# A change to a kernel

A Trainium2 kernel in raw Bass. Each change is traced through the code before it is run; then its result is given, and at the end why.

## The inputs

From the reference program:

~~~python
D_MODEL = 1024
BATCH = 1
SEQ = 2048
DEPTH = 2
DEC_BATCH = 8
DEC_SEQ = 4
PAST_LEN = 4096
PAGE_SIZE = 128
N_MIXERS = 2
N_A = (DEPTH + 1) // 2
N_B = DEPTH // 2
D_PLE = 256
EPS = 1e-6
D_RNN = D_MODEL
N_LRU_BLOCKS = 8
LRU_BLOCK = D_RNN // N_LRU_BLOCKS
CONV_W = 4
LRU_C = 8.0
HEAD_DIM = 64
N_HEADS = D_MODEL // HEAD_DIM
N_KV = N_HEADS // 4
GROUP = N_HEADS // N_KV
Q_W = N_HEADS * HEAD_DIM
KV_W = N_KV * HEAD_DIM
D_ATT = Q_W
WINDOW = 128
BLOCK = 128
ALIBI_MAX = 8.0
NEG_INF = -1e30
kernel_name = 'hybrid_rglru_swa_sink_decoder_step'
_drawn_inputs = setup_inputs
def setup_inputs(seed: int = 0) -> dict:
    key = jax.random.key(seed)
    ks = jax.random.split(key, 26)
    def nrm(k, shape, scale):
        return jax.random.normal(k, shape, jnp.float32) * scale
    a0 = jax.random.uniform(ks[20], (N_A, D_RNN), jnp.float32, 0.9, 0.999)
    s0 = a0 ** (1.0 / LRU_C)
    return {
        'x_prompt': nrm(ks[0], (BATCH, SEQ, D_MODEL), 1.0),
        'x_sample': nrm(ks[1], (DEC_BATCH, DEC_SEQ, D_MODEL), 1.0),
        'p_prompt': nrm(ks[2], (DEPTH, BATCH, SEQ, D_PLE), 1.0),
        'p_sample': nrm(ks[3], (DEPTH, DEC_BATCH, DEC_SEQ, D_PLE), 1.0),
        'state_lru_h': nrm(ks[4], (N_A, DEC_BATCH, D_RNN), 0.5),
        'state_conv': nrm(ks[5], (N_A, DEC_BATCH, CONV_W - 1, D_RNN), 1.0),
        'cache_k': nrm(ks[6], (N_B, DEC_BATCH, WINDOW, N_KV, HEAD_DIM), 1.0),
        'cache_v': nrm(ks[7], (N_B, DEC_BATCH, WINDOW, N_KV, HEAD_DIM), 1.0),
        'norm_g': 1.0 + nrm(ks[8], (DEPTH, D_MODEL), 0.02),
        'final_norm_g': 1.0 + nrm(ks[9], (D_MODEL,), 0.02),
        'ple_norm_g': 1.0 + nrm(ks[10], (DEPTH, D_MODEL), 0.02),
        'w_ple_gate': nrm(ks[11], (DEPTH, D_MODEL, D_MODEL), D_MODEL ** -0.5),
        'w_ple_proj': nrm(ks[12], (DEPTH, D_PLE, D_MODEL), D_PLE ** -0.5),
        'w_in_a': nrm(ks[13], (N_A, D_MODEL, 2 * D_RNN), D_MODEL ** -0.5),
        'conv_w_a': nrm(ks[14], (N_A, CONV_W, D_RNN), CONV_W ** -0.5),
        'conv_b_a': nrm(ks[15], (N_A, D_RNN), 0.01),
        'w_rgate': nrm(ks[16], (N_A, N_LRU_BLOCKS, LRU_BLOCK, LRU_BLOCK), LRU_BLOCK ** -0.5),
        'b_rgate': nrm(ks[17], (N_A, D_RNN), 0.01),
        'w_igate': nrm(ks[18], (N_A, N_LRU_BLOCKS, LRU_BLOCK, LRU_BLOCK), LRU_BLOCK ** -0.5),
        'b_igate': nrm(ks[19], (N_A, D_RNN), 0.01),
        'lru_lambda': jnp.log(s0) - jnp.log1p(-s0),
        'w_out_a': nrm(ks[21], (N_A, D_RNN, D_MODEL), D_RNN ** -0.5),
        'w_in_b': nrm(ks[22], (N_B, D_MODEL, Q_W + 2 * KV_W + D_ATT), D_MODEL ** -0.5),
        'sinks': nrm(ks[23], (N_B, N_HEADS), 0.5),
        'w_out_b': nrm(ks[24], (N_B, D_ATT, D_MODEL), D_ATT ** -0.5),
    }
def setup_inputs(seed=0):
    import zlib
    import numpy as np
    out = dict(_drawn_inputs(seed))
    spreads = {}
    factors = {'final_norm_g': 8.11, 'ple_norm_g': 29.313, 'b_rgate': 8.0, 'b_igate': 8.0, 'sinks': 7.054}
    for name, (base, spread) in spreads.items():
        noise = np.random.default_rng([zlib.crc32(name.encode()), seed]).standard_normal(out[name].shape)
        drawn = base * np.exp(spread * noise) if base else spread * noise
        out[name] = jnp.asarray(drawn.astype(out[name].dtype))
    for name, factor in factors.items():
        out[name] = (out[name] * factor).astype(out[name].dtype)
    return out
~~~

## The kernel

This version passes the check below. Parts that the changes do not touch are left out, as marked.

~~~python
from contextlib import ExitStack
import concourse.bass as bass
from concourse import mybir
F32 = mybir.dt.float32
F32R = mybir.dt.float32r
ALU = mybir.AluOpType
ACT = mybir.ActivationFunctionType
AX_X = mybir.AxisListType.X
D = 1024
KT = D // 128
SEQ = 2048
GROUPS = 4
TP = SEQ // GROUPS
NSEQ, ST = 8, 4
SG = NSEQ // GROUPS
TS = SG * ST
T = TP + TS
C = T // 2
TB = C - TS
TAPS = 4
PREV = TAPS - 1
SEG = PREV + ST
PAD = 2
FLAT = TP + PAD + SG * SEG
XBW = FLAT + PREV
S0 = TP + PAD
NH, HD, NKV = 16, 64, 4
WIN = 128
BLK = 128
NB = TP // BLK
NU = NB * NKV
SW = WIN + ST
EPS = 1e-6
MASKED = 1e33
ORDER = [("X", 0), ("X", 1), ("X", 2)]
# ... lines 36 to 40 left out
Z0 = len(ORDER)
for _m in range(KT):
    ORDER += [("Z", _m), ("P", _m)]
L1 = len(ORDER)
# ... lines 45 to 47 left out
G1 = len(ORDER)
ORDER += [("g", m) for m in range(KT)]
O1 = len(ORDER)
ORDER += [("o", m) for m in range(KT)]
Z1 = len(ORDER)
for _m in range(KT):
# ... lines 54 to 61 stand in the diff
_turn = 0
for _b in ORDER:
# ... lines 64 to 75 left out
V_G0, V_G1, V_P0, V_P1, V_FIN = 0, 8, 16, 24, 32
V_CW, V_CB, V_BR, V_BI, V_LAM, V_SINK, V_SINKS = 40, 72, 80, 88, 96, 104, 120
# ... lines 78 to 84 stand in the diff
        self.per, self.head, self.step = per, head, step
    def at(self, g, n):
        if isinstance(g, tuple):
            g, n = g[0], n + g[1] * self.per
        assert (isinstance(g, int) and g) or self.head + n > 0
        return g * (self.per * self.step) + (self.head + n) * self.step
def build(nc, A):
    ctx = ExitStack()
    with ctx:
# ... lines 94 to 97 left out
        def sb(name, shape, dt=F32):
            n = 4
            for s in shape:
                n *= s
            off = place[0]
            place[0] += (n + 31) // 32 * 32
            return sb_at(name, shape, dt, off)
        H = sb("resid", [KT, T])
        a_at = place[0]
        Ahi = sb("a_hi", [KT, T], F32R)
        Alo = sb("a_lo", [KT, T], F32R)
        Bhi = sb("b_hi", [KT, T], F32R)
        Blo = sb("b_lo", [KT, T], F32R)
        Q = sb_at("q", [KT, T], F32, a_at)
        LR = sb("lru_or_o", [4, FLAT])
# ... lines 113 to 118 left out
        VN = sb_at("vs_new", [SG, NKV * HD], F32, p_at + 8 * 2 * SG * SW + 4 * SG * NKV * HD)
# ... lines 120 to 123 left out
        WRI = sb("w_ri", [2 * KT, 128])
# ... lines 125 to 134 left out
        SC = sb_at("scores", [3, 4, 2 * BLK], F32, t_at)
        PT = sb_at("probs_t", [2, 4 * BLK], F32, t_at + 12288)
        VT = sb_at("v_t", [2, T], F32, t_at)
        PS_ = sb_at("p_stage", [2, T], F32, t_at)
# ... lines 139 to 145 stand in the diff
        ACC = sb("square_sum", [T])
        ACCN = sb("square_sum_in0", [T])
        DIST = sb("dist", [2 * BLK])
# ... lines 149 to 151 left out
        ONE = sb("ones", [128])
        VEC = sb("vec", [NVEC])
# ... lines 154 to 156 left out
        OS = sb("os", [KT, TS])
# ... lines 158 to 169 left out
        PSUM = ctx.enter_context(nc.psum_tensor("psum", [128, 8, 512], F32))
# ... lines 171 to 174 left out
        def samples(ap):
            return ap.rearrange("p (s t) -> p s t", t=ST)
        def segments(ap):
            return ap.rearrange("p (s w) -> p s w", w=SEG)
        def stage(name, per, head=0, step=1):
            return Stage(nc, ctx, name, per, head, step)
# ... lines 181 to 184 left out
        w_in = [stage(f"w_in{i}", NBLK // STAGE, step=16) for i in range(STAGE)]
# ... lines 186 to 200 left out
        hi = {o: stage(o + "_hi", KT) for o in ops}
        lo = {o: stage(o + "_lo", KT) for o in ops}
        p_hi, p_lo = stage("p_hi_done", 2), stage("p_lo_done", 2)
        norms = ("in0", "fin", "pl0", "in1", "pl1")
        squared = {o: stage("sq_" + o, KT) for o in norms}
# ... lines 206 to 211 stand in the diff
        ri_done = stage("ri_done", KT)
# ... lines 213 to 216 left out
        lru_done = stage("lru_done", KT)
        tanh_done = stage("tanh_done", 4 * KT)
        y_val = {o: stage(o + "_val", KT) for o in ("y0", "y1")}
# ... lines 220 to 226 left out
        p_ready = stage("p_ready", NU + 1)
        t_done = stage("t_done", NU + 1)
# ... lines 229 to 234 stand in the diff
        act_chain = stage("act_chain", ACT_CHAIN)
        block = ctx.enter_context(nc.Block())
        @block.sync
        def _(sp):
            def load_weights(g, j):
                if not (isinstance(g, int) and j < STAGE):
                    sp.wait_ge(w_lo.sem, w_lo.at(g, j - STAGE + 1))
                c, s = j % NBLK, j % STAGE
                if is_small(c):
                    n = KT * (ORDER[c][0] == "p") + ORDER[c][1]
                    sp.dma_start(WS[:, s, 0:2, :], A["w_small"][n]).then_inc(w_in[s].sem, 16)
                else:
                    n = sum(not is_small(x) for x in range(c))
                    sp.dma_start(WS[:, s, :, :], A["w_big"][n]).then_inc(w_in[s].sem, 16)
# ... lines 249 to 257 left out
            def load_x(g, k, group):
                if k >= 2 or not isinstance(g, int):
                    sp.wait_ge(lo["in0"].sem, lo["in0"].at(g, k - 1))
                sp.dma_start(XS[:, k % 2, :], group_of(A["x"], group)[:, k, :]).then_inc(x_in[k % 2].sem, 16)
            load_x(0, 0, 0)
            load_x(0, 1, 0)
# ... lines 264 to 277 stand in the diff
                    if c == 11:
# ... lines 279 to 306 left out
                        sp.dma_start(vo[WIN - ST:], VN[0:ST]).then_inc(kv_out.sem, 16)
# ... lines 308 to 315 stand in the diff
            sp.dma_start(A["h_out"], HC[:]).then_inc(end_out.sem, 16)
            sp.dma_start(A["conv_out"], CC[:]).then_inc(end_out.sem, 16)
            sp.dma_start(A["k_out"], K[:, :, 0:BLK]).then_inc(end_out.sem, 16)
            sp.dma_start(A["v_out"], V[:, 0, :]).then_inc(end_out.sem, 16)
            sp.wait_ge(end_out.sem, 5 * 16)
# ... lines 321 to 328 stand in the diff
                n = 2 if is_small(j) else KT
                pool.wait_ge(w_hi.sem, w_hi.at(g, j + 1))
                nc.gpsimd.tensor_tensor(WL[:, j % RING, 0:n, :], WS[:, j % STAGE, 0:n, :],
                                        WH[:, j % RING, 0:n, :].bitcast(F32), ALU.subtract).then_inc(w_lo.sem, 1)
            def add_square(g, o, k):
                acc = ACCN if o == "in0" else ACC
                slot = {"fin": 0, "in0": 1}.get(o, k % 2)
                pool.wait_ge(squared[o].sem, squared[o].at(g, k + 1))
# ... lines 337 to 368 stand in the diff
            def link(g, ins):
                chain[0] += 1
                ins.then_inc(act_chain.sem, 1)
                act.wait_ge(act_chain.sem, act_chain.at(g, chain[0]))
            def split_high(g, j):
                act.wait_ge(w_in[j % STAGE].sem, w_in[j % STAGE].at(g, j // STAGE + 1))
                if not (isinstance(g, int) and j < RING):
                    act.wait_ge(proj_done.sem, proj_done.at(g, j - RING + 1))
                n = 2 if is_small(j) else KT
                nc.scalar.activation(WH[:, j % RING, 0:n, :], WS[:, j % STAGE, 0:n, :], ACT.Copy).then_inc(w_hi.sem, 1)
# ... lines 379 to 387 left out
            def x_tile(g, k):
                act.wait_ge(x_in[k % 2].sem, x_in[k % 2].at(g, k // 2 + 1))
                square(g, "in0", k, XS[:, k % 2, :])
                scaled_high(g, "in0", k, Ahi[:, k, :], XS[:, k % 2, :], V_G0 + k)
            def root(g, n, banks, dst):
# ... lines 393 to 401 stand in the diff
                    act.wait_ge(lru_done.sem, lru_done.at(g, n))
# ... lines 403 to 410 left out
                link(g, nc.scalar.activation(AA[:], TR[:], ACT.Exp, scale=C1[:, 0, n:n + 1], bias=C1[:, 0, n:n + 1]))
                nc.scalar.activation(TR[:], AA[:], ACT.Square).then_inc(decay_done.sem, 1)
# ... lines 413 to 421 stand in the diff
                for i in range(4):
                    nc.scalar.activation(sc[:, i, 0:width], sc[:, i, 0:width], ACT.Exp, bias=NM[:, s, i:i + 1],
                                         accum_out=DEN[:, s, i:i + 1])
                nc.scalar.activation(ES[:, s, :], ES[:, s, :], ACT.Exp).then_inc(exp_done.sem, 1)
            act.wait_ge(consts_in.sem, 6 * 16)
            act.wait_ge(dve_setup.sem, 2)
# ... lines 428 to 455 stand in the diff
                        square(g, o, m, H[:, m, :])
                        scaled_high(g, o, m, dst[:, m, :], H[:, m, :], V_P + m)
                        if m == 6:
# ... lines 459 to 462 left out
                            nc.scalar.activation(Phi[:], PS_[:], ACT.Copy).then_inc(p_hi.sem, 1)
# ... lines 464 to 472 stand in the diff
                        scaled_high(g, "in1", m, Bhi[:, m, :], H[:, m, :], V_G1 + m)
                    if kind == "p":
                        act.wait_ge(h_new["fin"].sem, h_new["fin"].at(g, m + 1))
                        square(g, "fin", m, H[:, m, :])
                    if c in (Q1 + 1, Q1 + 2):
                        t = c - Q1 - 1
                        act.wait_ge(v_turned.sem, v_turned.at(g, t + 1))
                        nc.scalar.activation(V[:, 1:, t * 128:(t + 1) * 128],
                                             PSUM[:, 6 + t, :].rearrange("p (b f) -> p b f", f=128), ACT.Copy)
                        nc.scalar.activation(VN[0:ST, :, t * 128:(t + 1) * 128],
# ... lines 483 to 514 stand in the diff
                                 bias=EPT[:, 0:1]).then_inc(root_done.sem, 1)
        @block.vector
        def _(dve):
            v = nc.vector
            chain = [0]
            def link(g, ins):
                chain[0] += 1
                ins.then_inc(dve_chain.sem, 1)
                dve.wait_ge(dve_chain.sem, dve_chain.at(g, chain[0]))
            def product(g, c):
                dve.wait_ge(proj_done.sem, proj_done.at(g, c + 1))
            def low(g, o, k, dst_lo, dst_hi, src, col):
# ... lines 527 to 545 stand in the diff
                v.tensor_tensor(xb[:, PREV + C:PREV + TP], PSUM[:, 2 * p + 1, 0:TB], RN[:, C:TP], ALU.mult)
                v.tensor_tensor(seg[:, :, PREV:], samples(PSUM[:, 2 * p + 1, TB:C]), samples(RN[:, TP:T]),
                                ALU.mult).then_inc(proj_free.sem, 1)
                dve.wait_ge(proj_free.sem, proj_free.at(g, AT["X", n] + 1))
# ... lines 550 to 561 left out
            def recur(g, n):
                dve.wait_ge(decay_done.sem, decay_done.at(g, n + 1))
                v.scalar_tensor_tensor(TR[:], TR[:], 1.0, TH[:], ALU.add, ALU.mult).then_inc(q2_done.sem, 1)
                dve.wait_ge(xc_done.sem, xc_done.at(g, n + 1))
                v.scalar_tensor_tensor(TI[:], TI[:], 1.0, XC[:, n % 2, :], ALU.add, ALU.mult)
                link(g, v.memset(segments(AA[:, S0:])[:, :, PREV - 1], 0.0))
# ... lines 568 to 573 stand in the diff
            def half_gate(g, c, slot, r):
# ... lines 575 to 583 stand in the diff
                product(g, c + 1)
                v.scalar_tensor_tensor(halves(GH[:, s, :]), halves(TG[:, s, :]), 1.0, pair(3), ALU.add,
                                       ALU.mult).then_inc(proj_free.sem, 1)
# ... lines 587 to 610 left out
            def divide(g, ev, sc, width):
# ... lines 612 to 614 left out
                link(g, v.reciprocal(DEN[:, s, :], DEN[:, s, :]))
# ... lines 616 to 626 stand in the diff
                ins.then_inc(dve_setup.sem, 1)
# ... lines 628 to 650 left out
            for n in range(FREE_HEAD):
# ... lines 652 to 657 stand in the diff
                link(g, v.memset(XB[:, :, PREV + TP:PREV + S0], 0.0))
                for c in range(NBLK):
# ... lines 660 to 685 stand in the diff
                    if kind in "Oo":
# ... lines 687 to 694 left out
                        if m == KT - 1:
# ... lines 696 to 698 left out
                            v.tensor_tensor(Plo[:], PS_[:], Phi[:].bitcast(F32), ALU.subtract).then_inc(p_lo.sem, 1)
                    if kind in "Zz":
                        i = (KT if kind == "Z" else 3 * KT) + m
                        if m == 0:
                            inverse(g, N_PL0 if kind == "Z" else N_PL1, R[:])
# ... lines 704 to 716 stand in the diff
# ... lines 717 to 727 left out
                    if kind == "q":
# ... lines 729 to 731 left out
                        if m == KT - 1:
                            dve.wait_ge(proj_free.sem, proj_free.at(g, c + 1))
                            for s in range(SG):
                                ins = v.tensor_copy(
                                    QS[:, s, :, 0:2 * ST].rearrange("p k (j t) -> p k j t", t=ST),
# ... lines 737 to 743 stand in the diff
                                        ALU.add).then_inc(s_read.sem, 1)
                        dve.wait_ge(s_read.sem, s_read.at(g, 1))
# ... lines 746 to 766 stand in the diff
# ... lines 767 to 769 left out
            dve.wait_ge(root_done.sem, root_done.at(GROUPS, 1))
# ... lines 771 to 774 left out
        def _(pe):
            def project(g, c, hi_t, lo_t, ready, k0=0, k1=None):
# ... lines 777 to 782 left out
                for k in range(k0, k1):
                    if ready is not None:
                        pe.wait_ge(ready.sem, ready.at(g, k + 1))
                    for n, (w, x) in enumerate(((WH, hi_t), (WH, lo_t), (WL, hi_t))):
                        for a in range(2):
                            ins = nc.tensor.matmul(PSUM[:, 2 * p + a, 0:C], w[:, s, k, :], x[:, k, a * C:(a + 1) * C],
                                                   start=(k == 0 and n == 0), stop=(k == nk - 1 and n == 2))
                if k1 == nk:
# ... lines 791 to 797 stand in the diff
                ins.then_inc(ms_done.sem, 1)
            def final_sum(g):
                pe.wait_ge(added["fin"].sem, added["fin"].at(g, 0))
                pe.wait_ge(proj_free.sem, proj_free.at(g, 0))
                for a in range(2):
                    ins = nc.tensor.matmul(PSUM[:, 6 + a, 0:C], ONE[:], ACC[:, a * C:(a + 1) * C], start=True, stop=True)
                ins.then_inc(ms_done.sem, 1)
# ... lines 805 to 830 left out
            def unit_scores(g, u):
                kv, b = divmod(u, NB)
                pe.wait_ge(s_read.sem, s_read.at(g, u + 1))
                for j in range(2):
                    for par in range(2):
                        h0 = 64 * par
                        keys = K if key_half(kv, par) else KX
                        ins = nc.tensor.matmul(PSUM[:, 4 + par, j * 2 * BLK:(j + 1) * 2 * BLK],
                                               Q[h0:h0 + 64, 2 * kv + j, b * BLK:(b + 1) * BLK],
                                               keys[h0:h0 + 64, kv // 2, b * BLK:(b + 2) * BLK], start=True, stop=True)
                ins.then_inc(s_done.sem, 1)
# ... lines 842 to 862 left out
            def sample_scores(g):
                for kv in range(NKV):
                    for s in range(SG):
                        for par in range(2):
                            h0 = 64 * par
                            keys = KS if key_half(kv, par) else KSX
                            ins = nc.tensor.matmul(PSUM[32 * kv:32 * kv + 32, 4 + par, s * SW:(s + 1) * SW],
                                                   QS[h0:h0 + 64, s, kv, :], keys[h0:h0 + 64, kv // 2, s, :],
                                                   start=True, stop=True)
# ... lines 872 to 878 stand in the diff
                    ins = nc.tensor.matmul(PSUM[0:ST, 7, i * 128:(i + 1) * 128], ss[:, i * SW + WIN:(i + 1) * SW],
                                           IDN[:], start=True, stop=True)
                ins.then_inc(t_done.sem, 1)
            def sample_values(g):
# ... lines 883 to 885 left out
                for par in range(2):
                    for s in range(SG):
                        for kv in range(NKV):
# ... lines 889 to 892 left out
                            ins = nc.tensor.matmul(o, VN[0:ST, s, kv * HD:(kv + 1) * HD], PT[0:ST, 1, cols],
                                                   start=False, stop=True)
                ins.then_inc(o_done.sem, 1)
# ... lines 896 to 919 stand in the diff
                        project(g, c, Phi, Plo, None)
                    elif kind in "Zzkvq":
                        a, b, o = (Ahi, Alo, "pl0") if kind == "Z" else (Bhi, Blo, "pl1" if kind == "z" else "in1")
                        if c in (Z0, L1, Z1):
                            project(g, c, a, b, lo[o])
                            n = {Z0: N_PL0, L1: N_IN1, Z1: N_PL1}[c]
# ... lines 926 to 931 stand in the diff
                        turn_values(g, 1)
                    if c == G1 - 1:
                        project(g, G1, Bhi, Blo, None, 0, KT // 2)
                        pe.wait_ge(q_ready.sem, q_ready.at(g, 1))
# ... lines 936 to 955 stand in the diff
# ... lines 956 to 981 left out
    for kv in range(NKV):
# ... lines 983 to 1039 left out
~~~

## The check

Each version is built for the chip and then run in the instruction-level simulator with its race detector on. The run must end, and the outputs must be finite and agree with the reference within bounds. A version can fail by a data race, a semaphore race, a deadlock, NaN or inf, wrong values, a read of memory that it has not written, or a refusal by the build. The simulator fills memory that was never written with NaN and refuses most reads of bytes that still belong to an earlier tile.

## Change 1, to the kernel above

~~~diff
--- before.py
+++ after.py
@@ -54,8 +54,11 @@
     ORDER += [("z", _m), ("p", _m)]
 NBLK = len(ORDER)
 AT = {b: c for c, b in enumerate(ORDER)}
-RING, STAGE = 3, 2
+RING, STAGE = 4, 2
+AHEAD = RING - 1
 assert NBLK % RING == 0 and NBLK % STAGE == 0
+FILL = (KT - 2) * KT // NU
+WHOLE = {max(0, -(-KT * (j - 1) // FILL) - 1): j for j in range(1, KT)}
 RI_BEFORE = {2: 0, 3: 1}
 RI_BEFORE.update({2 * n: n for n in range(2, KT)})
 PAIR = []
@@ -78,7 +81,7 @@
 NVEC = 124
 N_IN0, N_FIN, N_PL0, N_IN1, N_PL1 = range(5)
 NORMS = 5
-DVE_CHAIN, ACT_CHAIN = 146, 8
+DVE_CHAIN, ACT_CHAIN = 129, 8
 class Stage:
     def __init__(self, nc, ctx, name, per, head=0, step=1):
         self.sem = ctx.enter_context(nc.semaphore(name))
@@ -139,7 +142,7 @@
         XS = sb_at("x_stage", [2, T], F32, t_at + 8 * T)
         assert 16384 <= place[0] - t_at and 16 * T <= place[0] - t_at
         GH = sb("gate_half", [2, T])
-        TG = sb("gate_tanh", [2, T])
+        TG = sb("gate_tanh", [3, T])
         R = sb("inv_rms", [T])
         RN = sb("inv_rms_in0", [T])
         SQ = sb("square", [2, T])
@@ -206,6 +209,7 @@
         added = {o: stage("add_" + o, KT - 1, head=int(o == "fin")) for o in norms}
         ms_done = stage("ms_done", NORMS)
         root_done = stage("root_done", NORMS)
+        rn_ready = stage("rn_ready", 1)
         h_new = {o: stage("h_" + o, KT) for o in ("in1", "fin")}
         y_fin = stage("y_fin", KT)
         xc_done = stage("xc_done", KT)
@@ -229,6 +233,7 @@
         pt_ready = stage("pt_ready", NU + 1)
         o_done = stage("o_done", NU + 1)
         o_read = stage("o_read", NU)
+        silu_done = stage("silu_done", 2 * KT)
         os_read = stage("os_read", 1)
         carry_done = stage("carry_done", 1)
         dve_chain = stage("dve_chain", DVE_CHAIN)
@@ -264,14 +269,16 @@
             for dst, src in ((VEC[:], A["vec"]), (DIST[:], A["dist"][0]), (DIST0[:], A["dist"][1]),
                              (TBS[:], A["bias_s"]), (IDN[:], A["ident"]), (WRI[:], A["w_ri"])):
                 sp.dma_start(dst, src).then_inc(consts_in.sem, 16)
-            load_weights(0, 0)
-            load_weights(0, 1)
+            for j in range(STAGE):
+                load_weights(0, j)
             sp.dma_start(H[:], A["x"][0]).then_inc(h_in.sem, 16)
             for k in range(2, KT):
                 load_x(0, k, 0)
+            for j in range(STAGE, AHEAD):
+                load_weights(0, j)
             with sp.Fori(0, GROUPS) as g:
                 for c in range(NBLK):
-                    load_weights(g, c + STAGE)
+                    load_weights(g, c + AHEAD)
                     if c == 0:
                         sp.dma_start(CST[:], group_of(A["conv_state"], g)).then_inc(state_in.sem, 16)
                         sp.dma_start(HST[:], group_of(A["h_state"], g)).then_inc(state_in.sem, 16)
@@ -308,8 +315,11 @@
                     if c == O1 + 4:
                         sp.wait_ge(proj_done.sem, proj_done.at(g, O1 + 1))
                         sp.dma_start(PS_[:], group_of(A["p1"], g)).then_inc(p_in.sem, 16)
-                    if c > Z1 and (c - Z1) % 2:
-                        load_x((g, 1), (c - Z1) // 2, g + 1)
+                    if c == O1 + 5:
+                        load_x((g, 1), 0, g + 1)
+                        load_x((g, 1), 1, g + 1)
+                    if c > Z1 and (c - Z1) % 2 and (c - Z1) // 2 + 2 < KT:
+                        load_x((g, 1), (c - Z1) // 2 + 2, g + 1)
             sp.wait_ge(y_fin.sem, y_fin.at(GROUPS, KT))
             sp.dma_start(A["y_out"][GROUPS], H[:]).then_inc(end_out.sem, 16)
             sp.wait_ge(carry_done.sem, carry_done.at(GROUPS, 0))
@@ -321,8 +331,8 @@
             sp.wait_ge(y_out.sem, y_out.at(GROUPS, 0))
             sp.wait_ge(state_out.sem, state_out.at(GROUPS, 0))
             sp.wait_ge(kv_out.sem, kv_out.at(GROUPS, 0))
-            for s in range(STAGE):
-                sp.wait_ge(w_in[s].sem, w_in[s].at(GROUPS, 1))
+            for j in range(AHEAD):
+                sp.wait_ge(w_in[j % STAGE].sem, w_in[j % STAGE].at(GROUPS, j // STAGE + 1))
         @block.gpsimd
         def _(pool):
             def split_low(g, j):
@@ -337,32 +347,68 @@
                 if k >= 2:
                     pool.wait_ge(added[o].sem, added[o].at(g, k - 1))
                 nc.gpsimd.tensor_tensor(acc[:], acc[:], SQ[:, slot, :], ALU.add).then_inc(added[o].sem, 1)
+            def y_value(g, o, i, t):
+                pool.wait_ge(silu_done.sem, silu_done.at(g, i + 1))
+                tg = TG[:, t % 3]
+                if o == "y0":
+                    nc.gpsimd.tensor_tensor(tg[:, 0:TP], tg[:, 0:TP], LR[:, t % 4, 0:TP], ALU.mult)
+                    ins = nc.gpsimd.tensor_tensor(samples(tg[:, TP:T]), samples(tg[:, TP:T]),
+                                                  segments(LR[:, t % 4, S0:])[:, :, PREV:], ALU.mult)
+                else:
+                    pool.wait_ge(o_read.sem, o_read.at(g, 4 * (t // 2) + NB))
+                    nc.gpsimd.tensor_tensor(tg[:, 0:TP], tg[:, 0:TP], LR[:, t % 4, 0:TP], ALU.mult)
+                    ins = nc.gpsimd.tensor_tensor(tg[:, TP:T], tg[:, TP:T], OS[:, t, :], ALU.mult)
+                ins.then_inc(y_val[o].sem, 1)
+            def y_low(g, o, t, dst_lo, dst_hi):
+                pool.wait_ge(hi[o].sem, hi[o].at(g, t + 1))
+                nc.gpsimd.tensor_tensor(dst_lo[:, t, :], TG[:, t % 3, :], dst_hi[:, t, :].bitcast(F32),
+                                        ALU.subtract).then_inc(lo[o].sem, 1)
             nc.gpsimd.memset(ONE[:], 1.0).then_inc(memset_done.sem, 1)
             for t in (HC, CC, K, KX, V, QS):
                 nc.gpsimd.memset(t[:], 0.0).then_inc(memset_done.sem, 1)
             nc.gpsimd.memset(ACC[:], 0.0).then_inc(added["fin"].sem, 1)
             nc.gpsimd.memset(EPT[:], EPS).then_inc(memset_done.sem, 1)
-            split_low(0, 0)
-            split_low(0, 1)
+            for j in range(STAGE):
+                split_low(0, j)
             for k in range(1, KT):
                 add_square(0, "in0", k)
+            for j in range(STAGE, AHEAD):
+                split_low(0, j)
             with pool.Fori(0, GROUPS) as g:
                 for c in range(NBLK):
                     kind, m = ORDER[c - 1] if c else ("", 0)
-                    sum_first = m and kind in "Oo" or m == KT - 1
+                    if kind == "G":
+                        y_value(g, "y0", m, m)
+                        split_low(g, c + AHEAD)
+                        y_low(g, "y0", m, Blo, Bhi)
+                        continue
+                    if kind == "g":
+                        split_low(g, c + AHEAD)
+                        if m in (1, 3, 4, 6):
+                            kv = (1, 3, 4, 6).index(m)
+                            for t in (2 * kv, 2 * kv + 1):
+                                y_value(g, "y1", KT + t, t)
+                            for t in (2 * kv, 2 * kv + 1):
+                                y_low(g, "y1", t, Alo, Ahi)
+                        continue
+                    sum_first = m and kind in "Oo"
                     if not sum_first:
-                        split_low(g, c + 2)
+                        split_low(g, c + AHEAD)
                     if m and kind in "Oo":
                         add_square(g, "pl0" if kind == "O" else "pl1", m)
-                    if m and kind == "P":
+                    if kind == "P" and m > 1:
+                        add_square(g, "in1", m - 1)
+                    if kind == "P" and m == KT - 1:
                         add_square(g, "in1", m)
-                    if m and kind == "p":
-                        add_square(g, "fin", m)
-                        add_square((g, 1), "in0", m)
+                    if kind == "p":
+                        if m > 1:
+                            add_square(g, "fin", m - 1)
+                        if m < KT - 1:
+                            add_square((g, 1), "in0", m + 1)
                     if sum_first:
-                        split_low(g, c + 2)
+                        split_low(g, c + AHEAD)
+                add_square(g, "fin", KT - 2)
                 add_square(g, "fin", KT - 1)
-                add_square((g, 1), "in0", KT - 1)
         @block.scalar
         def _(act):
             chain = [0]
@@ -393,9 +439,12 @@
                 act.wait_ge(ms_done.sem, ms_done.at(g, n + 1))
                 nc.scalar.activation(halves(dst), PSUM[:, banks:banks + 2, 0:C], ACT.Sqrt, scale=1.0 / D,
                                      bias=EPT[:, 0:1]).then_inc(root_done.sem, 1)
-            def gate_tanh(g, c, slot):
+            def gate_tanh(g, c, o=None):
+                t = ORDER[c][1]
                 act.wait_ge(proj_free.sem, proj_free.at(g, c + 1))
-                nc.scalar.activation(TG[:, slot, :], GH[:, slot, :], ACT.Tanh).then_inc(tanh_done.sem, 1)
+                if o and t >= 3:
+                    act.wait_ge(lo[o].sem, lo[o].at(g, t - 2))
+                nc.scalar.activation(TG[:, t % 3 if o else t % 2, :], GH[:, t % 2, :], ACT.Tanh).then_inc(tanh_done.sem, 1)
             def gates(g, n):
                 act.wait_ge(ri_done.sem, ri_done.at(g, n + 1))
                 if n:
@@ -413,9 +462,9 @@
             def decay_root(g, n):
                 act.wait_ge(q2_done.sem, q2_done.at(g, n + 1))
                 nc.scalar.activation(TR[:], TR[:], ACT.Sqrt, scale=0.25).then_inc(q2_root.sem, 1)
-            def y_high(g, o, t, dst, slot):
+            def y_high(g, o, t, dst):
                 act.wait_ge(y_val[o].sem, y_val[o].at(g, t + 1))
-                nc.scalar.activation(dst[:, t, :], TG[:, slot, :], ACT.Copy).then_inc(hi[o].sem, 1)
+                nc.scalar.activation(dst[:, t, :], TG[:, t % 3, :], ACT.Copy).then_inc(hi[o].sem, 1)
             def exps(g, ev, sc, width):
                 s = ev if ev == 0 else 1 + (ev - 1) % 3
                 act.wait_ge(nm_ready.sem, nm_ready.at(g, ev + 1))
@@ -428,28 +477,29 @@
             nc.scalar.activation(SP[:, 1, :], SP[:, 0, :], ACT.Exp, scale=-1.0).then_inc(act_setup.sem, 1)
             act.wait_ge(dve_setup.sem, 3)
             act.wait_ge(memset_done.sem, 8)
-            split_high(0, 0)
-            split_high(0, 1)
+            for j in range(STAGE):
+                split_high(0, j)
             for k in range(KT):
                 x_tile(0, k)
+            for j in range(STAGE, AHEAD):
+                split_high(0, j)
+            root(0, N_IN0, 4, RN[:])
             with act.Fori(0, GROUPS) as g:
                 chain[0] = 0
                 for c in range(NBLK):
                     kind, m = ORDER[c]
                     if kind == "g":
                         continue
-                    split_high(g, c + 2)
+                    split_high(g, c + AHEAD)
+                    if c and ORDER[c - 1][0] == "G":
+                        y_high(g, "y0", ORDER[c - 1][1], Bhi)
                     if c == 1:
-                        root(g, N_IN0, 4, RN[:])
                         root(g, N_FIN, 6, R[:])
                     if c in RI_BEFORE:
                         gates(g, RI_BEFORE[c])
-                    if kind == "G":
-                        gate_tanh(g, c, m % 2)
-                    if c in RI_BEFORE:
                         decay_root(g, RI_BEFORE[c])
                     if kind == "G":
-                        y_high(g, "y0", m, Bhi, m % 2)
+                        gate_tanh(g, c, "y0")
                     if kind in "Oo":
                         o, V_P, dst = ("pl0", V_P0, Ahi) if kind == "O" else ("pl1", V_P1, Bhi)
                         act.wait_ge(proj_free.sem, proj_free.at(g, c + 1))
@@ -464,9 +514,14 @@
                     if c in (Z0, L1, Z1):
                         root(g, {Z0: N_PL0, L1: N_IN1, Z1: N_PL1}[c], 4, R[:])
                     if kind in "Zz":
-                        gate_tanh(g, c, m % 2)
+                        gate_tanh(g, c)
                         if kind == "z":
-                            x_tile((g, 1), m)
+                            if m == 0:
+                                x_tile((g, 1), 0)
+                            if m < KT - 1:
+                                x_tile((g, 1), m + 1)
+                            else:
+                                root((g, 1), N_IN0, 4, RN[:])
                     if kind == "P":
                         act.wait_ge(h_new["in1"].sem, h_new["in1"].at(g, m + 1))
                         square(g, "in1", m, H[:, m, :])
@@ -483,32 +538,34 @@
                                              PSUM[0:ST, 4 + t, 0:SG * 128].rearrange("p (s f) -> p s f", f=128),
                                              ACT.Copy).then_inc(v_ready.sem, 1)
                     if c == G1 - 1:
-                        split_high(g, G1 + 2)
-                        exps(g, 0, SC[:, 1].rearrange("p a b -> p (a b)")[:, 0:4 * SW].rearrange(
+                        split_high(g, G1 + AHEAD)
+                        exps(g, 0, SC[:, 2].rearrange("p a b -> p (a b)")[:, 0:4 * SW].rearrange(
                             "p (i w) -> p i w", w=SW), SW)
-                        gate_tanh(g, G1, 0)
+                        gate_tanh(g, G1, "y1")
+                        exps(g, 1, SC[:, 0], 2 * BLK)
                         act.wait_ge(t_done.sem, t_done.at(g, 1))
                         nc.scalar.activation(PT[:, 0, :], PSUM[:, 6, :], ACT.Copy)
                         nc.scalar.activation(PT[0:ST, 1, :], PSUM[0:ST, 7, :], ACT.Copy).then_inc(pt_ready.sem, 1)
-                        exps(g, 1, SC[:, 0], 2 * BLK)
                         for u in range(NU):
                             kv, b = divmod(u, NB)
                             if u + 1 < NU:
                                 exps(g, u + 2, SC[:, (u + 1) % 3], 2 * BLK)
                             act.wait_ge(t_done.sem, t_done.at(g, u + 2))
                             nc.scalar.activation(PT[:], PSUM[:, 6:8, :], ACT.Copy).then_inc(pt_ready.sem, 1)
-                            if u % 2 == 0 and u // 2 + 1 < KT:
-                                split_high(g, G1 + u // 2 + 3)
+                            if u in WHOLE:
+                                split_high(g, G1 + WHOLE[u] + AHEAD)
                             act.wait_ge(o_done.sem, o_done.at(g, u + 2))
                             s = 2 * (kv % 2)
                             nc.scalar.activation(LR[:, s:s + 2, b * BLK:(b + 1) * BLK],
                                                  PSUM[:, 6, 0:2 * BLK].rearrange("p (j q) -> p j q", j=2),
                                                  ACT.Copy).then_inc(o_read.sem, 1)
-                            if b == NB - 1:
-                                for t in (2 * kv, 2 * kv + 1):
-                                    y_high(g, "y1", t, Ahi, t % 2)
-                            if u % 2 and u // 2 + 1 < KT:
-                                gate_tanh(g, G1 + u // 2 + 1, (u // 2 + 1) % 2)
+                            if b == 0 and u:
+                                for t in (2 * kv - 2, 2 * kv - 1):
+                                    y_high(g, "y1", t, Ahi)
+                            if u in WHOLE:
+                                gate_tanh(g, G1 + WHOLE[u], "y1")
+                        y_high(g, "y1", KT - 2, Ahi)
+                        y_high(g, "y1", KT - 1, Ahi)
                 assert chain[0] == ACT_CHAIN, chain[0]
             act.wait_ge(ms_done.sem, ms_done.at(GROUPS, 1))
             nc.scalar.activation(halves(R[:]), PSUM[:, 6:8, 0:C], ACT.Sqrt, scale=1.0 / D,
@@ -527,19 +584,20 @@
                 dve.wait_ge(hi[o].sem, hi[o].at(g, k + 1))
                 v.scalar_tensor_tensor(dst_lo[:, k, :], src, VEC[:, col:col + 1], dst_hi[:, k, :].bitcast(F32),
                                        ALU.mult, ALU.subtract).then_inc(lo[o].sem, 1)
-            def y_low(g, o, k, dst_lo, dst_hi, slot):
-                dve.wait_ge(hi[o].sem, hi[o].at(g, k + 1))
-                v.tensor_tensor(dst_lo[:, k, :], TG[:, slot, :], dst_hi[:, k, :].bitcast(F32),
-                                ALU.subtract).then_inc(lo[o].sem, 1)
             def inverse(g, n, dst):
                 dve.wait_ge(root_done.sem, root_done.at(g, n + 1))
-                link(g, v.reciprocal(dst, dst))
+                ins = v.reciprocal(dst, dst)
+                if n == N_IN0:
+                    ins.then_inc(rn_ready.sem, 1)
+                else:
+                    link(g, ins)
             def conv(g, n, p):
                 xb = XB[:, n % 2, :]
                 product(g, AT["X", n])
                 seg = segments(xb[:, S0 + PREV:])
                 if n == 0:
                     dve.wait_ge(state_in.sem, state_in.at(g, 2))
+                    dve.wait_ge(rn_ready.sem, rn_ready.at(g, 1))
                 v.tensor_copy(seg[:, :, 0:PREV], CST[:, n])
                 v.tensor_copy(xb[:, 0:PREV], CC[:, n])
                 v.tensor_tensor(xb[:, PREV:PREV + C], PSUM[:, 2 * p, 0:C], RN[:, 0:C], ALU.mult)
@@ -568,6 +626,8 @@
                 dve.wait_ge(q2_root.sem, q2_root.at(g, n + 1))
                 link(g, v.tensor_tensor(TI[:], TI[:], TR[:], ALU.mult))
                 link(g, v.tensor_copy(segments(TI[:, S0:])[:, :, PREV - 1], HST[:, n]))
+                if n >= 4:
+                    dve.wait_ge(y_val["y0"].sem, y_val["y0"].at(g, n - 3))
                 link(g, v.tensor_tensor_scan(LR[:, n % 4, :], AA[:], TI[:], HC[:, n:n + 1], ALU.mult, ALU.add))
                 v.tensor_copy(HSO[:, n], segments(LR[:, n % 4, S0:])[:, :, SEG - 1])
                 v.tensor_copy(HC[:, n:n + 1], LR[:, n % 4, TP - 1:TP]).then_inc(lru_done.sem, 1)
@@ -575,9 +635,11 @@
                 product(g, c)
                 v.scalar_tensor_tensor(halves(GH[:, slot, :]), pair(PAIR[c]), 0.5, halves(r), ALU.mult,
                                        ALU.mult).then_inc(proj_free.sem, 1)
-            def silu(g, i, slot):
-                dve.wait_ge(tanh_done.sem, tanh_done.at(g, i + 1))
-                link(g, v.scalar_tensor_tensor(TG[:, slot, :], TG[:, slot, :], 1.0, GH[:, slot, :], ALU.add, ALU.mult))
+            def silu(g, i):
+                dve.wait_ge(tanh_done.sem, tanh_done.at(g, (i if i < KT else i + KT) + 1))
+                tg = TG[:, i % KT % 3, :]
+                v.scalar_tensor_tensor(tg, tg, 1.0, GH[:, i % 2, :], ALU.add, ALU.mult)\
+                 .then_inc(silu_done.sem, 1)
             def embed(g, c, i, m, o):
                 s = m % 2
                 dve.wait_ge(tanh_done.sem, tanh_done.at(g, i + 1))
@@ -616,11 +678,6 @@
                 for i in range(4):
                     ins = v.tensor_scalar(sc[:, i, 0:width], sc[:, i, 0:width], DEN[:, s, i:i + 1], None, ALU.mult)
                 ins.then_inc(p_ready.sem, 1)
-            def gated(g, t):
-                s = t % 2
-                silu(g, 2 * KT + t, s)
-                v.tensor_tensor(TG[:, s, 0:TP], TG[:, s, 0:TP], LR[:, t % 4, 0:TP], ALU.mult)
-                v.tensor_tensor(TG[:, s, TP:T], TG[:, s, TP:T], OS[:, t, :], ALU.mult).then_inc(y_val["y1"].sem, 1)
             n_set = [0]
             def setup(ins):
                 n_set[0] += 1
@@ -652,6 +709,7 @@
                 v.memset(SP[:, n, :], 0.0).then_inc(proj_free.sem, 1)
             for k in range(KT):
                 low(0, "in0", k, Alo, Ahi, XS[:, k % 2, :], V_G0 + k)
+            inverse(0, N_IN0, RN[:])
             with dve.Fori(0, GROUPS) as g:
                 chain[0] = 0
                 dve.wait_ge(lo["in0"].sem, lo["in0"].at(g, KT))
@@ -660,26 +718,16 @@
                     kind, m = ORDER[c]
                     if kind == "g":
                         continue
+                    if c in RI_BEFORE:
+                        recur(g, RI_BEFORE[c])
+                    if kind == "X":
+                        conv(g, m, PAIR[c])
                     if c == 2:
-                        recur(g, 0)
-                    if c == 1:
-                        inverse(g, N_IN0, RN[:])
-                        conv(g, 0, PAIR[0])
-                        conv(g, 1, PAIR[1])
                         inverse(g, N_FIN, R[:])
-                    if kind == "X" and c > 1:
-                        conv(g, m, PAIR[c])
                     if kind == "G":
                         half_gate(g, c, m % 2, RN[:])
-                    if c in RI_BEFORE and c > 2:
-                        recur(g, RI_BEFORE[c])
-                    if kind == "G":
-                        silu(g, m, m % 2)
-                        v.tensor_tensor(TG[:, m % 2, 0:TP], TG[:, m % 2, 0:TP], LR[:, m % 4, 0:TP], ALU.mult)
-                        v.tensor_tensor(samples(TG[:, m % 2, TP:T]), samples(TG[:, m % 2, TP:T]),
-                                        segments(LR[:, m % 4, S0:])[:, :, PREV:], ALU.mult)\
-                         .then_inc(y_val["y0"].sem, 1)
-                        y_low(g, "y0", m, Blo, Bhi, m % 2)
+                        dve.wait_ge(lru_done.sem, lru_done.at(g, m + 1))
+                        silu(g, m)
                     if 3 <= c < 7:
                         final(g, 2 * (c - 3))
                         final(g, 2 * (c - 3) + 1)
@@ -704,13 +752,15 @@
                         half_gate(g, c, m % 2, R[:])
                         if kind == "Z" and m:
                             low(g, "in1", m - 1, Blo, Bhi, H[:, m - 1, :], V_G1 + m - 1)
-                        if kind == "z" and m:
-                            low((g, 1), "in0", m - 1, Alo, Ahi, XS[:, (m - 1) % 2, :], V_G0 + m - 1)
+                        if kind == "z":
+                            for k in ((0, 1) if m == 0 else (m + 1,)):
+                                if k < KT:
+                                    low((g, 1), "in0", k, Alo, Ahi, XS[:, k % 2, :], V_G0 + k)
                         embed(g, c, i, m, "in1" if kind == "Z" else "fin")
                         if m == KT - 1 and kind == "Z":
                             low(g, "in1", m, Blo, Bhi, H[:, m, :], V_G1 + m)
                         if m == KT - 1 and kind == "z":
-                            low((g, 1), "in0", m, Alo, Ahi, XS[:, m % 2, :], V_G0 + m)
+                            inverse((g, 1), N_IN0, RN[:])
                     if kind == "k":
                         if m == 0:
                             inverse(g, N_IN1, R[:])
@@ -737,7 +787,7 @@
                                     Q[:, :, TP + s * ST:TP + (s + 1) * ST].rearrange("p (k j) t -> p k j t", j=2))
                             ins.then_inc(q_ready.sem, 1)
                     if c == G1 - 1:
-                        ss = SC[:, 1].rearrange("p a b -> p (a b)")[:, 0:4 * SW]
+                        ss = SC[:, 2].rearrange("p a b -> p (a b)")[:, 0:4 * SW]
                         s4 = ss.rearrange("p (i w) -> p i w", w=SW)
                         dve.wait_ge(s_done.sem, s_done.at(g, 1))
                         v.tensor_tensor(ss.rearrange("p (a w) -> p a w", a=2), PSUM[:, 4:6, 0:SG * SW], TBS[:],
@@ -746,21 +796,23 @@
                         row_max(g, 0, s4, V_SINKS)
                         half_gate(g, G1, 0, R[:])
                         divide(g, 0, s4, SW)
-                        dve.wait_ge(o_done.sem, o_done.at(g, 1))
-                        v.tensor_copy(OS[:].rearrange("p a b -> p (a b)"), PSUM[:, 6, 0:KT * TS]).then_inc(os_read.sem, 1)
                         scores(g, 0)
+                        silu(g, KT)
                         for u in range(NU):
                             kv, b = divmod(u, NB)
                             if u + 1 < NU:
                                 scores(g, u + 1)
+                            if u == 0:
+                                dve.wait_ge(o_done.sem, o_done.at(g, 1))
+                                v.tensor_copy(OS[:].rearrange("p a b -> p (a b)"),
+                                              PSUM[:, 6, 0:KT * TS]).then_inc(os_read.sem, 1)
                             divide(g, u + 1, SC[:, u % 3], 2 * BLK)
-                            if b == NB - 1:
-                                dve.wait_ge(o_read.sem, o_read.at(g, u + 1))
-                                for t in (2 * kv, 2 * kv + 1):
-                                    gated(g, t)
-                                    y_low(g, "y1", t, Alo, Ahi, t % 2)
-                            if u % 2 and u // 2 + 1 < KT:
-                                half_gate(g, G1 + u // 2 + 1, (u // 2 + 1) % 2, R[:])
+                            if u in WHOLE:
+                                j = WHOLE[u]
+                                half_gate(g, G1 + j, j % 2, R[:])
+                            elif u - 1 in WHOLE:
+                                silu(g, KT + WHOLE[u - 1])
+                        silu(g, 2 * KT - 1)
                         for t in (K, KX):
                             v.tensor_copy(t[:, :, 0:BLK], t[:, :, TP:TP + BLK])
                         v.tensor_copy(V[:, 0, :], V[:, NB, :])
@@ -791,7 +843,7 @@
                     ins.then_inc(proj_done.sem, 1)
             def mean_square(g, o, acc, roots):
                 pe.wait_ge(added[o].sem, added[o].at(g, KT - 1))
-                if roots:
+                if roots is not None:
                     pe.wait_ge(root_done.sem, root_done.at(g, roots))
                 for a in range(2):
                     ins = nc.tensor.matmul(PSUM[:, 4 + a, 0:C], ONE[:], acc[:, a * C:(a + 1) * C], start=True, stop=True)
@@ -872,7 +924,7 @@
                 ins.then_inc(s_done.sem, 1)
             def sample_turn(g):
                 pe.wait_ge(p_ready.sem, p_ready.at(g, 1))
-                ss = SC[:, 1].rearrange("p a b -> p (a b)")
+                ss = SC[:, 2].rearrange("p a b -> p (a b)")
                 for i in range(4):
                     nc.tensor.transpose(PSUM[:, 6, i * 128:(i + 1) * 128], ss[:, i * SW:i * SW + WIN], IDN[:])
                 for i in range(4):
@@ -896,24 +948,30 @@
             pe.wait_ge(consts_in.sem, 6 * 16)
             pe.wait_ge(memset_done.sem, 8)
             nc.tensor.matmul(PSUM[:, 0, 0:128], ONE[:], ONE[:], start=True, stop=True).then_inc(proj_done.sem, 1)
+            mean_square(0, "in0", ACCN, None)
             with pe.Fori(0, GROUPS) as g:
                 for c in range(NBLK):
                     kind, m = ORDER[c]
-                    if c == 1:
-                        mean_square(g, "in0", ACCN, 0)
-                        final_sum(g)
                     if c in RI_BEFORE:
                         gate_products(g, RI_BEFORE[c])
                     if c == G1 - 1:
                         pe.wait_ge(k_swapped.sem, k_swapped.at(g, 4))
                         pe.wait_ge(ks_in.sem, ks_in.at(g, 3))
                         pe.wait_ge(v_ready.sem, v_ready.at(g, 2))
-                    if kind in "XG":
+                    if c == 1:
+                        project(g, c, Ahi, Alo, None, 0, KT // 2)
+                        final_sum(g)
+                        project(g, c, Ahi, Alo, None, KT // 2)
+                    elif kind in "XG":
                         project(g, c, Ahi, Alo, lo["in0"] if c == 0 else None)
-                    elif kind == "O":
-                        project(g, c, Bhi, Blo, lo["y0"] if m == 0 else None)
-                    elif kind == "o":
-                        project(g, c, Ahi, Alo, lo["y1"] if m == 0 else None)
+                    elif kind in "Oo":
+                        a, b, o = (Bhi, Blo, "y0") if kind == "O" else (Ahi, Alo, "y1")
+                        if m == 0:
+                            for k0, k1 in ((0, KT - 2), (KT - 2, KT)):
+                                project(g, c, a, b, lo[o], k0, k1)
+                                project(g, c + 1, a, b, None, k0, k1)
+                        if m > 1:
+                            project(g, c, a, b, None)
                     elif kind in "Pp":
                         if m == 0:
                             pe.wait_ge(p_lo.sem, p_lo.at(g, 1 + (kind == "p")))
@@ -926,6 +984,8 @@
                             mean_square(g, o, ACC, n)
                         else:
                             project(g, c, a, b, None)
+                        if c == Z1 + 2 * (KT - 1):
+                            mean_square((g, 1), "in0", ACCN, 0)
                     if c == Q1:
                         turn_values(g, 0)
                     if c == Q1 + 1:
@@ -936,20 +996,21 @@
                         project(g, G1, Bhi, Blo, None, KT // 2)
                         sample_scores(g)
                         project(g, G1 + 1, Bhi, Blo, None, 0, KT // 2)
+                        unit_scores(g, 0)
+                        project(g, G1 + 1, Bhi, Blo, None, KT // 2)
                         sample_turn(g)
+                        unit_scores(g, 1)
                         sample_values(g)
-                        unit_scores(g, 0)
-                        unit_scores(g, 1)
                         for u in range(NU):
                             if u + 2 < NU:
                                 unit_scores(g, u + 2)
                             unit_turn(g, u)
-                            j = G1 + 1 + (u + 1) // 2
-                            if j < O1:
-                                if u % 2 == 0:
-                                    project(g, j, Bhi, Blo, None, KT // 2)
-                                else:
-                                    project(g, j, Bhi, Blo, None, 0, KT // 2)
+                            k = 2 * KT + FILL * u
+                            end = k + FILL
+                            while k < end:
+                                stop = min(end, (k // KT + 1) * KT)
+                                project(g, G1 + k // KT, Bhi, Blo, None, k % KT, stop - k // KT * KT)
+                                k = stop
                             unit_values(g, u)
             final_sum(GROUPS)
 def kernel(**inputs):
~~~

### Trace

1. The diff in order.
- RING becomes 4. AHEAD, FILL and WHOLE are new. DVE_CHAIN goes from 146 to 129.
- TG has three slots. `rn_ready` and `silu_done` are new.
- Pool: `y_value` and `y_low` move here (TG, LR, OS); square sums are shifted.
- ACT: `gate_tanh` gets a `lo` wait; the in0 root moves before the loop and to z7 for the next group; the attention walk follows WHOLE.
- DVE: in0 inverse moved, silu without products, `recur` gets a `y_val` wait, samples use SC slot 2.
- PE: in0 mean square moved before the loop and to Z1+14; O/o pairs interleaved; filler of 3 k-steps per unit.

2. Constants. TP=512, NB=4, NU=16, FILL=48//16=3. WHOLE={0:1, 2:2, 5:3, 7:4, 10:5, 13:6, 15:7}. PE's walk over k=16+3u ends block G1+2 (k 16..23) at u=2, G1+3 (through 31) at u=5, G1+4 (through 39) at u=7, G1+5 at u=10, G1+6 at u=13, and G1+7 at u=15. `half_gate` therefore asks for each block in the trip that completes it. DVE links lost: 16 silu and one in-loop in0 inverse, 146-17=129. The count agrees.

3. Weights in attention. ACT issues `split_high` for G1+2, G1+3, then G1+4 (u=0), G1+5 (2), G1+6 (5), G1+7 (7), G1+8 (10), G1+9 (13), G1+10 (15), and G1+11 at c=O1, so none is skipped. Each waits for `proj_done` of block j-4: G1+10 needs G1+6, finished at u=13. Pool has `split_low(G1+5)` ahead of `y_value` at m=1, and PE first uses that block at u=8. No cycle is found here.

4. Can the y pipeline deadlock? Pool at m=1 needs `o_read` 4 (u=3), and silu 0 and 1 (before the loop and u=1). ACT's `y_high` 0,1 comes at u=4. tanh 3 at u=5 waits for `lo` 1, which Pool gives after that `y_high`. In the middle, Pool m=4 needs `split_high(G1+8)` from u=10, silu 5 from u=11, and ACT takes `y_high` 4,5 at u=12. At the end tanh 7 (u=15) needs `y_low(4)`, and silu 7 follows the DVE loop. Pool m=6 needs G1+10, given at u=15. Closed by that ordering.

5. TG slots. tanh t writes t%3 after `lo` t-2, i.e. after `y_low(t-3)`, the slot's last reader. silu j waits for tanh count 2*KT+j+1 in the g phase; the count runs G, Z, g, z, matching `embed`'s 3*KT+m. Pool touches only SBUF operands, which is legal: the Trainium skill's PSUM page bars GpSimd from PSUM alone. Its eight cores are not mutually ordered, but these products stay on their own partitions.

6. LR for y0. `recur(n)` overwrites slot n%4 for n>=4 after `y_val` n-3, so Pool has read tile n-4. For y1, ACT's LR slot s is reused at kv+2. At u=8 the first such copy, for kv=2, writes LR before the printed `y_high` 2,3, but `y_high` 0,1 at u=4 already waited for `y_val` 1 and 2. Those tiles are the ones in slots 0,1. For kv=3 (u=12) the slots hold tiles 2,3, waited for at u=8. Closed.

7. XS at t_at+4160 overlaps SC slots 1 and 2. SP loads tiles 0 and 1 at O1+5, after its O1+4 wait for `proj_done` of block O1, which PE reaches after every unit. The first waits count 8g+7 of `lo["in0"]`, the second 8g+8. Later tiles wait for the low half two tiles back.

8. Attention start. The samples sit in SC slot 2, and `scores(g, 2)` first writes slot 2 at u=1. DVE waits `o_done` 1 at u=0, and that follows `sample_turn`'s reads. `unit_scores(0)` waits `s_read` 1. Closed.

9. Norm counts. `ms_done = stage("ms_done", NORMS)` has per=5, head=0. Now PE runs `mean_square(0, "in0", ACCN, None)` before the loop: count 1. In group 0 come fin 2, pl0 3, in1 4, pl1 5, and then `mean_square((g, 1), "in0", ACCN, 0)` at Z1+14: 6. For group 1, fin becomes 7=5+2, which `root(g, N_FIN, ...)` asks for as at(1,2). Inside the loop the count holds.

10. Is it also right after the loop? Group 3's last in0 sum has no group guard: it brings `ms_done` to 21. `final_sum(GROUPS)` makes 22. But the tail on ACT stands unchanged: `act.wait_ge(ms_done.sem, ms_done.at(GROUPS, 1))`, at(4,1)=21. Formerly the in0 sum ran within each group, so 20 came from the loop and the final sum was the 21st. Now the 21st is the in0 sum, which ACT itself already awaited in `root((g, 1), N_IN0, 4, RN[:])` at z7. The tail wait is passed at once.

11. What follows. ACT's last loop work is `square(g, "fin", 7, ...)`. It then issues the Sqrt over `PSUM[:, 6:8, 0:C]` into R. PE's `final_sum` must first wait for `added["fin"]`, which needs Pool's `add_square(g, "fin", KT - 1)`, itself behind that square. No printed wait holds the Sqrt until those matmuls are done. Its read of banks 6 and 7 and PE's write of them are unordered, and the read normally comes first, taking the last p projection's leftovers. The skill's PSUM page adds that two engines in one bank and quadrant collide.

12. DVE has the same fault: `dve.wait_ge(root_done.sem, root_done.at(GROUPS, 1))` is 21, met by the z7 in0 root. The final Sqrt is the 22nd increment. DVE's following lines are left out, yet any tail use of R there is not held behind ACT's write to R.

13. Could the head shift these waits? `root_done` and `ms_done` are both made without one, and at(4,1)=4*5+1. The loop's `mean_square((g, 1), ...)` waits `root_done` at 5(g+1), unaffected. So the miscount stands.

14. Weighing. Steps 3 to 8 close. Steps 10 to 12 are met on every schedule: the tail waits fall one increment short, leaving PSUM banks 6 and 7 unordered between PE and ACT, with R likely affected too. Wrong output values would also follow, but the race detector should report the unordered accesses first. The forecast is a data race.

Verdict before the run: it fails with a data race (chance of passing: 4 in 100).

### Result

The version deadlocked.

~~~text
DeadlockException: Deadlock detected!
simulate(): machine quiescent with 9 timeline(s) still parked — deadlock:
  Core 0: PL waits for ACT, ACT waits for PL.
  The program has branches, so an instruction said to be still to come may never run.
  Core 0: PL is stuck at I-1193 (TensorTensor, kernel.py:341): w_hi_done (Sem106) is 77 and must be >= 78. ACT I-1349 (Activation, kernel.py:424) adds 1 on each pass of its loop, and ACT is stuck in that loop at I-2373; 83 more instructions would add to it.
  Core 0: ACT is stuck at I-2373 (Activation, kernel.py:431): add_fin (Sem141) is 1 and must be >= 2. PL I-1195 (TensorTensor, kernel.py:349) would add 1, but comes 1 instruction after I-1193, where PL is stuck; 6 more instructions would add to it.
  Core 0: PE is stuck at I-8370 (RegisterAlu, just before kernel.py:840): w_lo_done (Sem107) is 77 and must be >= 78. PL I-672 (TensorTensor, kernel.py:341) adds 1 on each pass of its loop, and PL is stuck in that loop at I-1193; 83 more instructions would add to it.
  Core 0: SP is stuck at I-564 (DMACopy, kernel.py:250): w_lo_done (Sem107) is 77 and must be >= 78. PL I-672 (TensorTensor, kernel.py:341) adds 1 on each pass of its loop, and PL is stuck in that loop at I-1193; 83 more instructions would add to it.
  Core 0: DVE is stuck
~~~

## Trying a fix

The message closes a cycle between Pool and ACT in group 0. Pool sits in `split_low(g, 77)`, its turn c=74 (kind "p", m=2), with `w_hi_done` 77 of 78. Block 77 is split by ACT at step 74. ACT is at step 73 in `square(g, "fin", 2, ...)`, with `add_fin` 1 of 2: the memset only. Tile 1's sum comes right behind the stuck split, because the change delayed it to `add_square(g, "fin", m - 1)` after `split_low(g, c + AHEAD)`. Fin squares 1 to 7 share slot 0 of SQ, so from m=2 on square m likely waits for sum m-1. The repair puts that sum before the split, keeping the one-tile delay. Trace steps 10 to 12 found another miscount: both tail waits use at(GROUPS, 1)=21, where the final sum and root are number 22. Both are mended too.

~~~diff
--- before.py
+++ after.py
@@ -393,4 +393,6 @@
                         continue
                     sum_first = m and kind in "Oo"
+                    if kind == "p" and m > 1:
+                        add_square(g, "fin", m - 1)
                     if not sum_first:
                         split_low(g, c + AHEAD)
@@ -401,9 +403,6 @@
                     if kind == "P" and m == KT - 1:
                         add_square(g, "in1", m)
-                    if kind == "p":
-                        if m > 1:
-                            add_square(g, "fin", m - 1)
-                        if m < KT - 1:
-                            add_square((g, 1), "in0", m + 1)
+                    if kind == "p" and m < KT - 1:
+                        add_square((g, 1), "in0", m + 1)
                     if sum_first:
                         split_low(g, c + AHEAD)
@@ -568,5 +567,5 @@
                         y_high(g, "y1", KT - 1, Ahi)
                 assert chain[0] == ACT_CHAIN, chain[0]
-            act.wait_ge(ms_done.sem, ms_done.at(GROUPS, 1))
+            act.wait_ge(ms_done.sem, ms_done.at(GROUPS, 2))
             nc.scalar.activation(halves(R[:]), PSUM[:, 6:8, 0:C], ACT.Sqrt, scale=1.0 / D,
                                  bias=EPT[:, 0:1]).then_inc(root_done.sem, 1)
@@ -820,5 +819,5 @@
                 assert chain[0] == DVE_CHAIN, chain[0]
             chain[0] = 0
-            dve.wait_ge(root_done.sem, root_done.at(GROUPS, 1))
+            dve.wait_ge(root_done.sem, root_done.at(GROUPS, 2))
             link(GROUPS, v.reciprocal(R[:], R[:]))
             for k in range(KT):
~~~

Square m-1 was issued at ACT step Z1+2m-1, whose inputs need no block from Pool's turn Z1+2m+2, so the sum can go first and release square m. The loop still makes five fin sums and two follow, seven as before. The in0 sums need only splits issued before the next x tile. The tail counts become 22 for both semaphores. The main risk is a race at the group boundary or in the tail, which the deadlock hid and left-out lines may hold. Chance of passing: 70 in 100.

The patched version passed the check.

The deadlock is gone, and the patched version passed the check (it was not run on a chip). The patch cures the cycle and keeps the sums one tile late. In the "p" trips with m of 2 to 6 it gives up issuing `split_low` ahead of that sum. That ACT stood in `square` rests on left-out lines. No run tested the two tail hunks alone. By the printed lines, taking sum m at trip m again would cut the cycle too (not run).

## Why change 1 failed

The rule comes from the code: each queue meets its waits in program order, so the operation that frees a slot may not stand behind one whose input the slot's next writer issues later. Before the change, sum 1 came at p 1, and the split ahead of it needed only ACT's z 2, which precedes square 2. The engines would wait for these counts on a chip too, so it would hang (not run).

The tail has its own rule: a wait that is meant for an increment made after a loop has to count every increment that the loop and its prologue make on that semaphore. Before the change each in0 sum and root lay in its own group, so 20 increments preceded the final ones and 21 named them.

The trace in hindsight. Steps 3 and 4 ran Pool against ACT through attention ("No cycle is found here"), and no step ran the p phase, though step 1 noted "square sums are shifted". It was assumed that a sum taken one trip later costs nothing.

The printed lines `slot = {"fin": 0, "in0": 1}`, `add_square(g, "fin", m - 1)` after `split_low(g, c + AHEAD)`, and ACT's split before its square pointed to it for m=2; the wait inside `square` is left out.

Step 14 called the tail fault "met on every schedule", but the run deadlocked before the tail. Steps 9 to 13 hold in their counts. That second fault is real by the code, though no run showed it alone; the patched version waits for at(GROUPS, 2) on both semaphores.

To carry over. When a change delays an operation that frees a buffer slot, run the consumer's queue and the producer's queue side by side until the slot is written again: whatever now stands ahead of the freeing operation must not need something the producer issues only after its own wait for that slot.
